# A change to a kernel

A Trainium2 kernel in Tile. Each change is traced through the code before it is run; then its result is given, and at the end why.

## The inputs

From the reference program:

~~~python
D_MODEL = 1024
BATCH = 1
SEQ = 1024
DEPTH = 2
GRID_W = 64
CTX_LEN = 256
MIX_WIDTH = D_MODEL
GROUP_WIDTH = MIX_WIDTH // 4
Q_BLOCK = 128
ROPE_BASE = 10000.0
EPS = 1e-6
MLA_HEADS = 4
MLA_NOPE = 64
MLA_ROPE = 32
MLA_V = GROUP_WIDTH // MLA_HEADS
MLA_Q_RANK = 192
MLA_KV_RANK = 128
GQA_HEADS = 4
GQA_KV_HEADS = 2
GQA_HEAD_DIM = GROUP_WIDTH // GQA_HEADS
SSM_GROUP = 16
SSM_GROUPS = GROUP_WIDTH // SSM_GROUP
SSM_STATE = 64
HY_WIDTH = GROUP_WIDTH
HY_ORDER = 2
HY_EMB = 33
HY_BANDS = (HY_EMB - 1) // 2
HY_HIDDEN = 64
HY_CONV = 3
HY_FAST_DECAY = 0.3
HY_SLOW_DECAY = 1.5
HY_DECAY_TARGET = 1e-2
MLA_COLS = MLA_Q_RANK + MLA_KV_RANK + MLA_ROPE + GROUP_WIDTH
GQA_COLS = (GQA_HEADS + 2 * GQA_KV_HEADS) * GQA_HEAD_DIM + GROUP_WIDTH
SSM_COLS = 2 * GROUP_WIDTH
HY_COLS = (HY_ORDER + 1) * HY_WIDTH + GROUP_WIDTH
IN_COLS = MLA_COLS + GQA_COLS + SSM_COLS + HY_COLS
kernel_name = 'hybrid_parallel_group_dit_block'
~~~

The reference program's inputs, by name, type and shape:

~~~text
x: float32 [1, 1024, 1024]
c: float32 [1, 1024]
ctx: float32 [1, 256, 1024]
c_ctx: float32 [1024]
w_mod: float32 [2, 1024, 3072]
b_mod: float32 [2, 3072]
g_pre: float32 [2, 1024]
g_post: float32 [2, 1024]
w_in: float32 [2, 1024, 2912]
w_out: float32 [2, 1024, 1024]
mla_g_cq: float32 [2, 192]
mla_w_uq: float32 [2, 192, 384]
mla_g_ckv: float32 [2, 128]
mla_w_ukv: float32 [2, 128, 512]
gqa_g_q: float32 [2, 64]
gqa_g_k: float32 [2, 64]
ssm_lambda_re: float32 [2, 2, 16, 64]
ssm_lambda_im: float32 [2, 2, 16, 64]
ssm_log_step: float32 [2, 2, 16]
ssm_b_re: float32 [2, 2, 16, 64, 16]
ssm_b_im: float32 [2, 2, 16, 64, 16]
ssm_c_re: float32 [2, 2, 16, 16, 64]
ssm_c_im: float32 [2, 2, 16, 16, 64]
ssm_d: float32 [2, 256]
ssm_glu_w: float32 [2, 256, 256]
ssm_glu_b: float32 [2, 256]
hy_conv_w: float32 [2, 3, 768]
hy_conv_b: float32 [2, 768]
hy_f_w1: float32 [2, 33, 64]
hy_f_b1: float32 [2, 64]
hy_f_freq1: float32 [2, 64]
hy_f_w2: float32 [2, 64, 64]
hy_f_b2: float32 [2, 64]
hy_f_freq2: float32 [2, 64]
hy_f_w3: float32 [2, 64, 1024]
hy_bias: float32 [2, 2, 256]
~~~

## The kernel

This version passes the check below. Parts that the changes do not touch are left out, as marked.

~~~python
import math
from contextlib import ExitStack
from functools import partial
import numpy as np
import concourse.bass as bass
import concourse.tile as tile
from concourse import mybir
from concourse._compat import with_exitstack
F32 = mybir.dt.float32
F32R = mybir.dt.float32r
I32 = mybir.dt.int32
AF = mybir.ActivationFunctionType
ALU = mybir.AluOpType
AX = mybir.AxisListType
PSUM = bass.MemoryType.PSUM
DRAM = bass.MemoryType.DRAM
ADD, SUB, MUL = ALU.add, ALU.subtract, ALU.mult
MAGIC = 12582912.0
R2 = 0.7071067811865476
EPS = 1e-6
MLA_SCALE = 96.0 ** -0.5
GQA_SCALE = 0.125
def _consts():
    f4 = np.float32
    C = {}
# ... lines 26 to 28 left out
    row = (n // 64).astype(np.float64)
# ... lines 30 to 48 left out
    C["bsel"] = bs
    C["eps"] = np.array([64 * EPS] * 4 + [EPS] * 2 + [96 * EPS, EPS], f4)
    j = np.arange(1024)
    lat = 8 * (j % 128) + j // 128
    j = np.arange(256)
    ctx = 8 * (j % 32) + j // 32
    feats, dec = [], []
    max_decay = math.log(1e-2) / 0.3
    min_decay = math.log(1e-2) / 1.5
    deltas = np.abs(np.linspace(min_decay, max_decay, 256, dtype=f4))
    for nn, order in ((1024, lat), (256, ctx)):
        tt = np.linspace(0.0, 1.0, nn, dtype=f4)[:, None]
        om = (2.0 * math.pi * np.arange(nn, dtype=f4)[:, None] / nn).astype(f4)
        bands = np.linspace(1e-4, 15, 16, dtype=f4)[None, :]
        ph = (bands * om).astype(f4).astype(np.float64)
        z = np.concatenate([tt, np.cos(ph), -np.sin(ph)], -1).astype(f4)
# ... lines 65 to 72 stand in the diff
    ph = ((4 * m + 1) * (8 * c + t)) % 4096
    ang = ph * (np.pi / 2048)
    C["dftf"] = np.ascontiguousarray(np.stack([np.cos(ang), -np.sin(ang)], 1).astype(f4))
    e = np.stack([np.cos(ang), -np.sin(ang)], 0) / 1024.0
    C["dfti"] = np.ascontiguousarray(e.transpose(3, 0, 2, 1).astype(f4))
    m, jj = np.meshgrid(np.arange(256), np.arange(256), indexing="ij")
    ph = ((4 * m + 1) * ctx[jj]) % 1024
    ang = ph * (np.pi / 512)
    full = np.stack([np.cos(ang), -np.sin(ang)], 0)
    f = full.transpose(2, 0, 1).reshape(2, 128, 2, 256)
    C["cdf"] = np.ascontiguousarray(f.transpose(1, 0, 2, 3).astype(f4))
# ... lines 84 to 94 stand in the diff
    L = {}
# ... lines 96 to 102 stand in the diff
    L["g_pre"] = ca(I["g_pre"].reshape(2, 8, 128).transpose(0, 2, 1))
    L["g_post"] = ca(I["g_post"])
    w = I["w_in"].reshape(2, 8, 128, 2912).transpose(0, 2, 1, 3)
    def blocks(colsets):
        return ca(np.stack([w[:, :, :, cs] for cs in colsets], 1))
    ar = np.arange
    hy = 1888
    ss = [1376, 1504]
    ss += [hy + comp * 256 + hf * 128 for hf in range(2) for comp in range(3)]
    ss += [352, 480, 1120, 1248, 1632, 1760, hy + 768, hy + 896]
    L["w_col"] = blocks([ar(s, s + 128) for s in ss])
    def halves(n):
        q = n // 4
        return np.concatenate([ar(0, q), ar(2 * q, 3 * q), ar(q, 2 * q), ar(3 * q, n)])
    h64, h32 = halves(64), halves(32)
# ... lines 118 to 132 left out
    g = np.stack([g, np.roll(g, 32, 1)], 2)
    L["gqk"] = ca(np.concatenate([g, g], 1))
    L["lam_re"] = ca(I["ssm_lambda_re"].transpose(0, 1, 3, 2).reshape(2, 128, 16))
    L["lam_im"] = ca(I["ssm_lambda_im"].transpose(0, 1, 3, 2).reshape(2, 128, 16))
    L["log_step"] = ca(I["ssm_log_step"])
    for nm in ("b_re", "b_im"):
        L[nm] = ca(I["ssm_" + nm].transpose(0, 1, 3, 2, 4).reshape(2, 128, 256))
    for nm in ("c_re", "c_im"):
        L[nm] = ca(I["ssm_" + nm].transpose(0, 1, 4, 2, 3).reshape(2, 128, 256))
    L["ssm_d"] = ca(I["ssm_d"].reshape(2, 2, 128).transpose(0, 2, 1))
    L["glu_w"] = ca(I["ssm_glu_w"].reshape(2, 2, 128, 256).transpose(0, 2, 1, 3))
    L["glu_b"] = ca(I["ssm_glu_b"].reshape(2, 2, 128).transpose(0, 2, 1))
    cw = I["hy_conv_w"].reshape(2, 3, 3, 2, 128)
    L["conv_w"] = ca(cw.transpose(0, 4, 2, 3, 1))
    L["conv_b"] = ca(I["hy_conv_b"].reshape(2, 3, 2, 128).transpose(0, 3, 1, 2))
# ... lines 148 to 155 stand in the diff
    def __init__(self, tc, A, out, dbg):
        self.tc, self.nc, self.A, self.out, self.dbg = tc, tc.nc, A, out, dbg or {}
        self.token = None
    def keep(self, ins):
        if self.token:
            self.tc.stamp_issue_order_token(ins.ins, self.token)
    def load(self, out, in_):
        out, in_ = (x.bitcast(F32) if x.dtype == F32R else x for x in (out, in_))
        self.nc.sync.dma_start(out=out, in_=in_)
    store = load
    def pool(self, name, **k):
        return self.tc.tile_pool(name=name, bufs=1, reuse_waits="tile", **k)
    def a(self, name="a"):
        return self.psx.tile([128, 512], F32, tag="a", name=name, bufs=2)
    def b(self, name="b"):
        return self.psx.tile([128, 512], F32, tag="b", name=name, bufs=2)
    def b2(self, name="b2"):
        return self.ps2.tile([128, 1024], F32, tag="b2", name=name)
    def b1(self, name="b1"):
        return self.ps1.tile([128, 512], F32, tag="b1", name=name)
    def f(self, name="f"):
        return self.psf.tile([128, 512], F32, tag="f", name=name)
    def mm(self, out, lhsT, rhs, start=True, stop=True):
        self.keep(self.nc.tensor.matmul(out, lhsT, rhs, start=start, stop=stop))
# ... lines 180 to 183 left out
    def tt(self, out, a, b, op, eng=None):
        self.keep((eng or self.nc.vector).tensor_tensor(out=out, in0=a, in1=b, op=op))
    def stt(self, out, a, s, b, op0, op1):
        self.keep(self.nc.vector.scalar_tensor_tensor(out=out, in0=a, scalar=s, in1=b, op0=op0, op1=op1))
    def ts(self, out, a, s1, s2=None, op0=MUL, op1=ADD, eng=None):
        eng = eng or self.nc.vector
        if s2 is None:
            self.keep(eng.tensor_scalar(out=out, in0=a, scalar1=s1, scalar2=None, op0=op0))
        else:
            self.keep(eng.tensor_scalar(out=out, in0=a, scalar1=s1, scalar2=s2, op0=op0, op1=op1))
    def act(self, out, in_, func=AF.Identity, **k):
        self.keep(self.nc.scalar.activation(out=out, in_=in_, func=func, **k))
    def lo(self, out_lo, src, hi, eng=None):
        self.tt(out_lo, src, hi.bitcast(F32), SUB, eng)
    def tr(self, out, in_):
        p = in_.shape[0]
        self.keep(self.nc.tensor.transpose(out, in_, self.ident[:p, :p]))
    def setup(self, es):
        tc = self.tc
        self.cp = es.enter_context(tc.tile_pool(name="const", bufs=1))
        self.ps1 = es.enter_context(tc.tile_pool(name="ps1", bufs=2, space=PSUM))
        self.psf = es.enter_context(tc.tile_pool(name="psf", bufs=2, space=PSUM))
        self.dram = es.enter_context(tc.tile_pool(name="dram", bufs=1, space=DRAM))
        cp, nc = self.cp, self.nc
        self.ident = cp.tile([128, 128], F32, name="ident")
        self.load(self.ident, self.A["ident"])
        self.nhalf = cp.tile([128, 16], F32, name="nhalf")
        nc.vector.memset(self.nhalf, -0.5)
        self.ones = cp.tile([128, 2], F32, name="ones")
# ... lines 213 to 238 stand in the diff
        gp = P.tile([128, 8], F32, tag="gpre", name="gpre")
# ... lines 240 to 271 stand in the diff
        A = self.A
        if i < 8:
            self.load(dst, A["x"].rearrange("(c t) d -> t c d", t=8)[i])
        else:
            v = A["ctx"].rearrange("(c t) d -> t c d", t=8)
            for q in range(4):
                self.load(dst[q * 32:(q + 1) * 32, :], v[4 * (i - 8) + q])
    def xn_tile(self, P, xt, xn, junk):
        ss = P.tile([128, 1], F32, tag="ss", name="ss", bufs=3)
        self.act(junk, xt, AF.Square, accum_out=ss)
        rs = P.tile([128, 1], F32, tag="rs", name="rs", bufs=3)
        self.rsqrt(rs, ss, 1, 1.0 / 1024)
        self.ts(xn, xt, rs)
    def norm_cols(self, P, tiles, xns, scl, shf, hh, hl):
        w = 0 if tiles[0] < 8 else 1
        n = 128 * len(tiles)
        c0 = tiles[0] * 128
        for k in range(0, 8, 2):
            ps = self.b1("xps").rearrange("p (k n) -> p k n", k=2)
            h = P.tile([128, 2, n], F32, tag="h32", name="h32", bufs=2)
            for j in range(2):
                for q, xn in enumerate(xns):
                    self.tr(ps[:, j, q * 128:(q + 1) * 128], xn[:, (k + j) * 128:(k + j + 1) * 128])
                a, b = scl[:, k + j, w:w + 1], shf[:, k + j, w:w + 1]
                if j:
                    self.ts(h[:, j], ps[:, j], a, b)
                else:
                    self.act(h[:, j], ps[:, j], AF.Identity, scale=a, bias=b)
# ... lines 300 to 319 stand in the diff
        while c0 < n:
            m = min(step if c0 else 512, n - c0)
            ps = self.f("ipc")
            c = slice(c0, c0 + m)
            for k in range(8):
                self.mm3(ps[:, :m], (hi(k), lo(k)), (self.hh[:, k, c], self.hl[:, k, c]), k == 0, k == 7)
            sink(ps, c0, m)
            c0 += m
    def inproj_raw(self, src, n, dst, P):
        def sink(ps, c0, m):
            o = P.tile([128, 512], F32, tag="ipo", name="ipo", bufs=3)
            self.nc.scalar.copy(o[:, :m], ps[:, :m])
            self.store(dst[:, c0:c0 + m], o[:, :m])
        self.inproj_cols(src, n, sink)
    SUMS = {0: (128, 0, 2, 0), 1: (128, 0, 2, 2), 2: (128, 2, 2, 4), 4: (128, 4, 1, 6), 6: (64, 4, 1, 6), 5: (128, 5, 1, 7)}
    def inproj_qkv(self, l, blk, P):
        late = []
        def sink(ps, c0, m):
# ... lines 338 to 343 left out
            sq = P.tile([128, 512], F32, tag="ipo", name="sq", bufs=3)
# ... lines 345 to 348 left out
            nt = len(late)
            q = ps[:, 384:384 + nt * k].rearrange("p (t k) -> p t k", k=k)
            for i, (sq, t) in enumerate(late):
                self.mm(q[:, i], sq[:r, t * 128:t * 128 + 128], self.bsel[:r, s:s + k], i == 0, i == nt - 1)
            late.clear()
            i1 = (c0 + m) // 128
            dst = self.rs[:, i1 - nt:i1, d:d + k]
            if blk == 6:
                self.tt(dst, q, dst, ADD)
            else:
                self.nc.vector.tensor_copy(dst, q)
        self.inproj_cols(self.A["w_qkv"][l, blk], 1280, sink, 384 if blk in self.SUMS else 512)
    def inproj_gate(self, l, g, n, P):
        def sink(ps, c0, m):
            th = P.tile([128, 512], F32, tag="ipo", name="ipt", bufs=3)
            self.act(th[:, :m], ps[:, :m], AF.Tanh, scale=0.5)
# ... lines 365 to 373 stand in the diff
        c1 = 6.28125
        c2 = 0.0019350051879882812
        c3 = 2 * math.pi - c1 - c2
        for c in (c1, c2, c3):
            self.stt(a, q, -c, a, MUL, ADD)
        pi = 3.1415925
        self.ts(a, a, pi, -pi, ALU.min, ALU.max)
        self.act(h, a, AF.Sin)
        return h
    def half_dft8(self, P, pe, po, dst, sub):
        W = 128
        s = P.tile([128, 3, W], F32, tag="hs", name="hs")
        u = P.tile([128, 2, W], F32, tag="hu", name="hu")
        g = P.tile([128, 3, W], F32, tag="hg", name="hg")
        tt, stt = self.tt, self.stt
        tt(s, pe[0][:, 1:4, :], pe[1][:, 3:0:-1, :], ADD)
        tt(u[:, 0, :], pe[0][:, 0, :], pe[1][:, 0, :], ADD)
        tt(u[:, 1, :], pe[0][:, 0, :], pe[1][:, 0, :], SUB)
        tt(g[:, 0, :], s[:, 0, :], s[:, 2, :], ADD)
        tt(g[:, 1, :], s[:, 0, :], s[:, 2, :], SUB)
        tt(g[:, 2, :], u[:, 0, :], s[:, 1, :], ADD)
        tt(s[:, 1, :], u[:, 0, :], s[:, 1, :], SUB)
        tt(dst[:, 0, :], g[:, 2, :], g[:, 0, :], ADD)
        tt(dst[:, 4, :], g[:, 2, :], g[:, 0, :], SUB)
        stt(s[:, 0, :], g[:, 1, :], R2, u[:, 1, :], MUL, ADD)
        stt(s[:, 2, :], g[:, 1, :], -R2, u[:, 1, :], MUL, ADD)
        d = P.tile([128, 3, W], F32, tag="hd", name="hd")
        f = P.tile([128, 2, W], F32, tag="hu", name="hf")[:, 0]
        O = P.tile([128, 3, W], F32, tag="hg", name="hO")
        tt(d, po[0][:, 1:4, :], po[1][:, 3:0:-1, :], SUB)
        tt(O[:, 1, :], d[:, 0, :], d[:, 2, :], SUB)
        tt(f, d[:, 0, :], d[:, 2, :], ADD)
        stt(O[:, 0, :], f, R2, d[:, 1, :], MUL, ADD)
        stt(O[:, 2, :], f, R2, d[:, 1, :], MUL, SUB)
# ... lines 408 to 534 stand in the diff
        s = P.tile([128, 2, 4, W], F32, tag="ds", name="ds")
        d = P.tile([128, 2, 4, W], F32, tag="dd", name="dd")
        tt(d, x[:, :, 0:4], x[:, :, 4:8], SUB, pool)
        tt(s, x[:, :, 0:4], x[:, :, 4:8], ADD)
        yield
        o = out.rearrange("p r t w -> p (r t) w")
        def pair(i, j):
# ... lines 542 to 546 left out
        tt(v, d[:, :, 0], d[:, ::-1, 2], SUB, pool)
        tt(pr, d[:, :, 1], d[:, :, 3], ADD, pool)
        tt(qt, d[:, :, 1], d[:, :, 3], SUB, pool)
# ... lines 550 to 565 left out
    def cmul(self, P, a, b, tags, shape, bufs=1):
# ... lines 567 to 576 left out
        self.act(out, x, AF.Identity, scale=cw[:, 1:2], bias=cb)
# ... lines 578 to 597 left out
    def long_conv(self, P, src, kd, last, sink):
        nc = self.nc
        kt = P.tile([128, 2, 8, 128], F32, tag="lk", name="lk")
        self.load(kt, kd)
        X = P.tile([128, 2, 8, 128], F32, tag="lX", name="lX")
        for part in range(2):
            for h in range(2):
                pd = self.a("ldft").rearrange("p (t c) -> p t c", t=4)
# ... lines 606 to 627 left out
    def hyena(self, l, P, hyD, kD, sc):
        nc = self.nc
        cw, cb = self.hy_taps(l, P, sc)
        self.ff = P.tile([128, 2, 8, 128], F32, name="hff")
# ... lines 632 to 634 left out
        for hf in range(2):
# ... lines 636 to 660 left out
    def hyena_ctx(self, l, P, hyD, kC, sc):
        nc = self.nc
        cw, cb = self.hy_taps(l, P, sc)
        cdf = P.tile([128, 2, 2, 256], F32, name="hcdf")
# ... lines 665 to 684 left out
        src = toks[0]
        for o in range(2):
            kt = P.tile([128, 2, 2, 256], F32, tag="hck", name="hck")
# ... lines 688 to 699 left out
            if o == 0:
                ps = self.b("hco").rearrange("p (a c) -> p a c", a=2)
                for a in range(2):
                    for i in range(4):
                        mt, ri = divmod(i, 2)
# ... lines 705 to 707 left out
                src = z
                yield
            else:
                for hf in range(2):
                    ps = self.b("hco")
                    for i in range(4):
                        mt, ri = divmod(i, 2)
# ... lines 715 to 718 left out
    def ssm_poles(self, l, P, Q):
        nc, A = self.nc, self.A
# ... lines 721 to 724 left out
        tt, ts, stt = self.tt, self.ts, self.stt
# ... lines 726 to 755 left out
        q, th, x, s, cm = t16(), t16(), t16(), t16(), t16()
# ... lines 757 to 788 left out
        mr = t16()
# ... lines 790 to 815 left out
        def cm_b(o, a, b, n, eng=None):
# ... lines 817 to 840 left out
        b0 = P.tile([128, 2, 16, 16], F32, name="b0")
        cw = Q.tile([128, 2, 16, 16], F32, name="cw")
        for ri, nm in enumerate(("re", "im")):
# ... lines 844 to 857 left out
        nc, tt = self.nc, self.tt
# ... lines 859 to 873 left out
        def at(i, m=1):
# ... lines 875 to 890 left out
    def ssm_tables(self, l, P, poles):
        nc, A = self.nc, self.A
        tt, ts, stt = self.tt, self.ts, self.stt
# ... lines 894 to 898 left out
        cp = P.tile([128, 2, 16, 32], F32, name="cpad")
# ... lines 900 to 905 left out
        G = 4
# ... lines 907 to 958 left out
        pad = P.tile([128, 352], F32, tag="sw0", name="pad")
# ... lines 960 to 970 left out
    def ssm(self, l, P, uD, yD, tabs, ctx):
        nc = self.nc
        tt = self.tt
        tD, eD, fD, mD, rho = tabs
        G = 2
        lo, hi = (0, 160) if ctx else (32, 160)
# ... lines 977 to 985 left out
        V, R = states(), readout(0)
# ... lines 987 to 995 left out
        def drive(gc):
# ... lines 997 to 1001 left out
            D = P.tile([128, 2, G, 192], F32, tag="sD", name="sD", bufs=2)
# ... lines 1003 to 1008 left out
        def scan(gc, V, tb, D):
            self.cmul(P, (D[:, 0], D[:, 1]), (tb[:, 0], tb[:, 1]), ("scm0", "scm1"), [128, G, 192], 2)
            nc.gpsimd.memset(V[0:64, :, :, 0:1], 0.0)
            nc.gpsimd.memset(V[64:128, :, :, 191:192], 0.0)
            for g in range(G):
                rb = rho[:, gc * G + g:gc * G + g + 1]
                for ri in range(2):
                    nc.vector.tensor_tensor_scan(V[0:64, ri, g, 1:192], rb[0:64].to_broadcast([64, 191]),
                                                 D[0:64, ri, g, 0:191], initial=0.0, op0=MUL, op1=ADD)
                    nc.vector.tensor_tensor_scan(V[64:128, ri, g, 190::-1], rb[64:128].to_broadcast([64, 191]),
                                                 D[64:128, ri, g, 191:0:-1], initial=0.0, op0=MUL, op1=ADD)
            c0 = P.tile([128, G, 192], F32, tag="scm0", name="sb0", bufs=2)
            c1 = P.tile([128, G, 192], F32, tag="scm1", name="sb1", bufs=2)
            tt(c0, V[:, 0], tb[:, 1], MUL, nc.gpsimd)
            tt(c1, V[:, 1], tb[:, 1], MUL, nc.gpsimd)
            tt(V[:, 0], V[:, 0], tb[:, 0], MUL)
            tt(V[:, 1], V[:, 1], tb[:, 0], MUL)
            tt(V[:, 0], V[:, 0], c1, ADD)
            tt(V[:, 1], V[:, 1], c0, SUB)
            if ctx:
                nc.gpsimd.tensor_copy(V[64:128, :, :, 0:32], V[64:128, :, :, 160:192])
# ... lines 1030 to 1059 left out
        nc, A = self.nc, self.A
# ... lines 1061 to 1068 left out
        for c0 in range(0, N, 256):
# ... lines 1070 to 1095 left out
    def split(self, P, ps, tag, bufs=3):
        r, n = ps.shape
        t = P.tile([128, 2, 256], F32R, tag=tag, name="sp", bufs=bufs)[:r, :, :n]
# ... lines 1099 to 1103 left out
        t = P.tile([128, 4, 128], F32R, tag="pv", name="pv", bufs=2).rearrange("p (m h) d -> p m h d", m=m)
# ... lines 1105 to 1110 left out
        hi = W.tile(shape, F32R, name=name + "h")
        lo = W.tile(shape, F32R, name=name + "l")
        raw = W.tile([128, shape[1]], F32, tag="pv", name="swr", bufs=2)
# ... lines 1114 to 1117 left out
    def prep(self, l, W, nq):
        nc, A = self.nc, self.A
# ... lines 1120 to 1134 left out
        raw = W.tile([128, 512], F32, tag="pv", name="swr", bufs=2)
# ... lines 1136 to 1143 left out
        for c0, n in self.CHUNKS:
# ... lines 1145 to 1156 left out
                y = W.tile([128, 3, 256], F32, tag="py", name="py")
# ... lines 1158 to 1165 left out
            def rotate(p):
                gi = p // 2
                R = temp()
# ... lines 1169 to 1198 left out
            R = rotate(2)
# ... lines 1200 to 1227 left out
            if need_q:
# ... lines 1229 to 1233 left out
                R = pr[0]
# ... lines 1235 to 1242 left out
    def attention(self, l, P, W, nq, side):
# ... lines 1244 to 1251 left out
        for kind, p in pairs:
# ... lines 1253 to 1277 left out
        def load_q(x):
# ... lines 1279 to 1282 left out
            if h == 0:
                c = slice(x["q"] * 256, x["q"] * 256 + 256)
                q = pr["q"] = W.tile([128, 2, 2, 256], F32R, tag="aq", name="aq", bufs=3)
                src = (self.gP if pr["kind"] == "g" else self.mQ)[p, :, :, c].rearrange("(h d) s n -> s d h n", h=2)
                self.load(q[0:64, 0], src[0])
                self.load(q[64:128, 0], src[1])
                if pr["kind"] == "m":
                    src = self.mS[p * 64:p * 64 + 64, :, c].rearrange("(h d) s n -> s d h n", h=2)
# ... lines 1291 to 1315 left out
        def scale(t, x, qi):
# ... lines 1317 to 1325 left out
        def exp(qi, x):
            m = x["m"]
            pt = W.tile([128, 1280], F32, tag="aP", name="aP", bufs=4)
# ... lines 1329 to 1333 left out
        def tr(c, x):
            ps = self.f("apt").rearrange("p (k q) -> p k q", k=2)
            for k in range(2):
                for qi in range(2):
                    j = 2 * c + k
                    self.tr(ps[:, k, qi * 128:qi * 128 + 128], x["pt"][qi][:, j * 128:j * 128 + 128])
            hi = W.tile([128, 2, 256], F32R, tag="aPh", name="aPh", bufs=3)
            lo = W.tile([128, 2, 256], F32R, tag="aPl", name="aPl", bufs=3)
            x["P"][c] = (ps, hi, lo)
        def hi(c, x):
            ps, h, _ = x["P"][c]
            self.keep(nc.scalar.copy(h, ps))
        def lo(c, x):
            ps, h, l_ = x["P"][c]
            self.lo(l_, ps, h)
# ... lines 1349 to 1397 left out
        for s in self.ORDER.split():
            nm, off = (s[:-2], int(s[-2:])) if s[-2:-1] in ("+", "-") else (s, 0)
# ... lines 1400 to 1413 left out
    def out_weights(self, l, P, R):
        wh = P.tile([128, 8, 1024], F32R, name="owh")
        wl = P.tile([128, 8, 1024], F32R, name="owl")
        for k in range(8):
            for h in (slice(0, 512), slice(512, 1024)):
                raw = R.tile([128, 512], F32, tag="owr", name="owr", bufs=2)
# ... lines 1420 to 1424 left out
    def outproj(self, l, P, i, w, gt, getx, putx):
# ... lines 1426 to 1439 left out
        ps = self.b2("ops")
        for k in range(8):
            st, sp = k == 0, k == 7
# ... lines 1443 to 1446 left out
        xt = P.tile([128, 1024], F32, tag="oxt", name="oxt")
        getx(xt, i)
        y = P.tile([128, 1024], F32, tag="oy", name="oy", bufs=4)
        ss = P.tile([128, 1], F32, tag="oss", name="oss", bufs=2)
        self.act(y, ps, AF.Square, accum_out=ss)
# ... lines 1452 to 1457 left out
def weave(*gens):
    out = [None] * len(gens)
    live = dict(enumerate(gens))
    while live:
        for i, g in list(live.items()):
            try:
                next(g)
            except StopIteration as e:
                out[i] = e.value
                del live[i]
    return out
@with_exitstack
def dit_kernel(ctx: ExitStack, tc: tile.TileContext, A, out, dbg=None):
# ... lines 1471 to 1476 left out
    for l in range(2):
        need = l == 0
        n = 1280 if need else 1024
        k.mixD = k.dram.tile([128, 8, 1280], F32, name=f"mixD{l}")
        k.gD = k.dram.tile([128, 8, 1280], F32, name=f"gD{l}")
        k.qkvD = k.dram.tile([128, 7, 1280], F32, name=f"qkvD{l}")
        uD = k.dram.tile([128, 2, 1280], F32, name=f"uD{l}")
        yD = k.dram.tile([128, 2, 1280], F32, name=f"yD{l}")
        hyD = k.dram.tile([128, 6, 1280], F32, name=f"hyD{l}")
        if l == 0:
            hp = ExitStack()
            H = hp.enter_context(k.pool("hp"))
            k.hh = H.tile([128, 8, 1280], F32R, name="hh")
            k.hl = H.tile([128, 8, 1280], F32R, name="hl")
        ws = ExitStack()
        k.wp = ws.enter_context(k.pool("wp", side="right"))
# ... lines 1493 to 1543 stand in the diff
        wo = ExitStack()
        k.ps2 = wo.enter_context(tc.tile_pool(name="ps2", bufs=2, space=PSUM))
        def side(R):
            O = wo.enter_context(k.pool("wo", side="right"))
            yield from k.out_weights(l, O, R)
        with k.pool("att") as W, k.pool("ast") as P:
            k.attention(l, P, W, n, side(W))
        w = k.wo
        if l == 0:
            hp = ExitStack()
            H = hp.enter_context(k.pool("hp"))
            k.hh = H.tile([128, 8, 1280], F32R, name="hh")
            k.hl = H.tile([128, 8, 1280], F32R, name="hl")
        with k.pool("op") as P:
            def getx(t, i):
                if l == 0:
                    k.load_x(t, i)
                else:
                    k.load(t, xD[:, i])
# ... lines 1563 to 1569 stand in the diff
                if i == tiles[-1]:
                    wo.close()
                if l == 0:
                    k.xn_tile(P, y, y, ps)
                    xns.append(y)
                    if len(xns) == 2:
                        k.norm_cols(P, (i - 1, i), xns, scl, shf, k.hh, k.hl)
                        xns = []
        if dbg and f"mix{l}" in dbg:
            k.store(dbg[f"mix{l}"].rearrange("a p n -> p a n")[:, :, :n], k.mixD[:, :, :n])
            k.store(dbg[f"gate{l}"].rearrange("a p n -> p a n")[:, :, :n], k.gD[:, :, :n])
        if dbg and "x1" in dbg and l == 0:
            k.store(dbg["x1"].rearrange("i p n -> p i n"), xD)
_OUTS = [((1, 1024, 1024), "float32")]
def kernel(**inputs):
# ... lines 1585 to 1588 left out
    feeds, A = {}, {}
# ... lines 1590 to 1592 left out
        A[name] = nc.dram_tensor(f"in_{name}_dram", a.shape, mybir.dt.from_np(a.dtype), kind="ExternalInput").ap()
    shape, dtype = _OUTS[0]
# ... lines 1595 to 1599 left out
~~~

## The check

Each version is built for the chip and then run in the instruction-level simulator with its race detector on. The run must end, and the outputs must be finite and agree with the reference within bounds. A version can fail by a data race, a semaphore race, a deadlock, NaN or inf, wrong values, a read of memory that it has not written, or a refusal by the build. The simulator fills memory that was never written with NaN and refuses most reads of bytes that still belong to an earlier tile. Tile gives a tile its slot at its first write; tiles of one tag take their slots in the order in which the code first writes them, while other ready work may be reordered; a deadlock over slots is found when the kernel is built.

## Change 1, to the kernel above

~~~diff
--- before.py
+++ after.py
@@ -65,8 +65,8 @@
         feats.append(z[order].T)
         dec.append(np.exp((-tt * deltas[None, :]).astype(np.float64)).astype(f4)[order])
     z = np.concatenate(feats, 1)
-    C["zlat"] = np.ascontiguousarray(np.concatenate([z[:, :512], z[:, 512:1024]], 0))
-    C["zctx"] = np.ascontiguousarray(np.pad(z[:, 1024:], ((0, 33), (0, 0))))
+    C["z"] = np.concatenate([np.concatenate([z[:, i * 512:i * 512 + 512], z[:, 1024 + i * 128:1152 + i * 128]], 1)
+                             for i in range(2)], 0)
     d = np.concatenate(dec, 0).reshape(10, 128, 2, 128)
     C["decay"] = np.ascontiguousarray(d.transpose(1, 2, 0, 3))
     c, t, m = np.meshgrid(np.arange(128), np.arange(8), np.arange(128), indexing="ij")
@@ -84,11 +84,7 @@
     g = (full / 256.0).reshape(2, 2, 128, 256)
     C["cdi"] = np.ascontiguousarray(g.transpose(2, 1, 0, 3).astype(f4))
     C["pad"] = np.ascontiguousarray(np.pad(np.eye(128, dtype=f4), ((0, 0), (112, 112))))
-    sel = np.zeros((3, 256), f4)
-    sel[0, :128] = 1
-    sel[1, 128:] = 1
-    sel[2, :] = 1
-    C["sel"] = sel
+    C["sel"] = np.array([[1, 0], [0, 1], [1, 0], [0, 1], [1, 1]], f4)
     return C
 def _layout(I):
     ca = np.ascontiguousarray
@@ -96,7 +92,7 @@
     L["x"] = ca(I["x"][0])
     L["ctx"] = ca(I["ctx"][0])
     L["cc"] = ca(np.stack([I["c"][0], I["c_ctx"]], 0).reshape(2, 8, 128).transpose(2, 1, 0))
-    wm = I["w_mod"].reshape(2, 8, 128, 24, 128)
+    wm = I["w_mod"].reshape(2, 8, 128, 6, 512)
     L["w_mod"] = ca(wm.transpose(0, 3, 2, 1, 4))
     L["b_modT"] = ca(I["b_mod"].reshape(2, 24, 128).transpose(0, 2, 1)[:, :, :16])
     L["b_modg"] = ca(I["b_mod"][:, None, 2048:])
@@ -148,8 +144,7 @@
     L["f_w1"] = ca(I["hy_f_w1"])
     L["f_w2"] = ca(I["hy_f_w2"])
     L["f_w3"] = ca(I["hy_f_w3"])
-    for nm in ("b1", "freq1", "b2", "freq2"):
-        L["f_" + nm] = ca(I["hy_f_" + nm][:, :, None])
+    L["f_par"] = ca(np.tile(np.stack([I["hy_f_" + nm] for nm in ("b1", "b2", "freq1", "freq2")], 2), (1, 2, 1)))
     L["hy_bias"] = ca(I["hy_bias"].reshape(2, 2, 2, 128).transpose(0, 3, 1, 2))
     return L
 class K:
@@ -213,26 +208,30 @@
         nc.vector.memset(self.ones, 1.0)
         self.bsel = cp.tile([128, 6], F32, name="bsel")
         self.load(self.bsel, self.A["bsel"])
+        self.sel = cp.tile([5, 2], F32, name="sel")
+        self.load(self.sel, self.A["sel"])
     def rsqrt(self, out, ss, n, scale):
         self.ts(out, ss, scale, EPS)
         self.tt(out, out, self.nhalf[:, :n], ALU.pow, self.nc.gpsimd)
-    def mod_blocks(self, l, P, blocks):
-        cc = P.tile([128, 8, 2], F32, tag="cc", name="cc")
+    def mod_setup(self, P):
+        cc = P.tile([128, 8, 2], F32, name="cc")
         self.load(cc, self.A["cc"])
-        sc = P.tile([128, 8, 2], F32, tag="csl", name="csl")
+        sc = P.tile([128, 8, 2], F32, name="csl")
         self.act(sc, cc, AF.Tanh, scale=0.5)
         self.stt(sc, sc, 1.0, cc, ADD, MUL)
         self.ts(sc, sc, 0.5)
-        for blk in blocks:
-            ps = self.f("mps")
-            for h in range(2):
-                w = self.wtile(("hi", "lo")[h], F32)
-                self.load(w, self.A["w_mod"][l, blk, :, h * 4:h * 4 + 4])
-                for k in range(4):
-                    self.mm(ps[:2, :128], sc[:, h * 4 + k, :], w[:, k, :], h + k == 0, h == 1 and k == 3)
-            ms = P.tile([2, 128], F32, tag="msb", name="msb")
-            self.nc.scalar.copy(ms, ps[:2, :128])
-            yield blk, ms
+        self.sp = self.cp.tile([128, 8, 4], F32R, name="csp")
+        self.nc.scalar.copy(self.sp[:, :, 0:2], sc)
+        self.lo(self.sp[:, :, 2:4], sc, self.sp[:, :, 0:2])
+    def mod_block(self, l, P, blk):
+        ps = self.f("mps")
+        for k in range(8):
+            hi, lo = self.wload(self.A["w_mod"][l, blk, :, k], [128, 512], P, 5, (self.nc.vector, self.nc.gpsimd)[k % 2])
+            self.mm(ps[:4], self.sp[:, k], hi, k == 0, False)
+            self.mm(ps[:2], self.sp[:, k, 0:2], lo, False, k == 7)
+        ms = P.tile([4, 512], F32, tag="msb", name="msb")
+        self.nc.scalar.copy(ms, ps[:4])
+        return ms
     def modulation(self, l, P):
         scl = self.cp.tile([128, 8, 2], F32, tag="scl", name="scl", bufs=2)
         shf = self.cp.tile([128, 8, 2], F32, tag="shf", name="shf", bufs=2)
@@ -240,32 +239,33 @@
         self.load(gp, self.A["g_pre"][l])
         bt = P.tile([128, 16], F32, tag="bmt", name="bmt")
         self.load(bt, self.A["b_modT"][l])
-        for blk, ms in self.mod_blocks(l, P, range(16)):
-            pt = self.f("mpt")
-            self.tr(pt[:, :2], ms)
-            k = blk % 8
-            dst = (shf if blk < 8 else scl)[:, k, :]
-            self.tt(dst, pt[:, :2], bt[:, blk:blk + 1].to_broadcast([128, 2]), ADD)
-            if blk >= 8:
-                self.ts(dst, dst, 1.0, gp[:, k:k + 1], ADD, MUL)
+        for blk in range(4):
+            ms = self.mod_block(l, P, blk)
+            pt = self.f("mpt")[:, :8].rearrange("p (k n) -> p k n", k=4)
+            for k in range(4):
+                self.mm(pt[:, k], ms[:, k * 128:(k + 1) * 128], self.sel[0:4, 0:2], k == 0, k == 3)
+            k = blk % 2 * 4
+            dst = (shf if blk < 2 else scl)[:, k:k + 4, :]
+            self.tt(dst, pt, bt[:, blk * 4:blk * 4 + 4].unsqueeze(2).to_broadcast([128, 4, 2]), ADD)
+            if blk >= 2:
+                self.stt(dst, dst, 1.0, gp[:, k:k + 4].unsqueeze(2).to_broadcast([128, 4, 2]), ADD, MUL)
         return scl, shf
     def mod_gates(self, l, P):
-        gD = self.dram.tile([2, 1024], F32, name=f"modg{l}")
-        for blk, ms in self.mod_blocks(l, P, range(16, 24)):
-            self.store(gD[:, (blk - 16) * 128:(blk - 15) * 128], ms)
+        gD = self.dram.tile([4, 1024], F32, name=f"modg{l}")
+        for blk in range(2):
+            self.store(gD[:, blk * 512:(blk + 1) * 512], self.mod_block(l, P, 4 + blk))
         return gD
     def gate_rows(self, l, which, P, gD):
         A = self.A
-        mg = P.tile([3, 1024], F32, tag="oy", name="mg", bufs=4)
-        self.load(mg[0:2, :], gD)
-        self.load(mg[2:3, :], A["b_modg"][l])
-        sel = P.tile([3, 128], F32, tag="sel", name="sel")
-        self.load(sel, A["sel"][:, which * 128:(which + 1) * 128])
+        mg = P.tile([5, 1024], F32, tag="oy", name="mg", bufs=4)
+        self.load(mg[0:4, :], gD)
+        self.load(mg[4:5, :], A["b_modg"][l])
         g = P.tile([128, 1024], F32, tag="gt", name="gt", bufs=2)
         self.load(g, A["g_post"][l].partition_broadcast(128))
         ps = self.b2("gps")
         for h in range(2):
-            self.mm(ps[:, h * 512:(h + 1) * 512], sel, mg[:, h * 512:(h + 1) * 512])
+            self.mm(ps[:, h * 512:(h + 1) * 512], self.sel[:, which:which + 1].to_broadcast([5, 128]),
+                    mg[:, h * 512:(h + 1) * 512])
         self.tt(g, ps, g, MUL)
         return g
     def load_x(self, dst, i):
@@ -300,20 +300,16 @@
             hi = hh[:, k:k + 2, c0:c0 + n]
             self.nc.vector.tensor_copy(hi, h)
             self.lo(hl[:, k:k + 2, c0:c0 + n], h, hi, self.nc.gpsimd)
-    def wtile(self, kind, dt, bufs=4):
-        return self.wp.tile([128, 4, 128], dt, tag="w" + kind, name="w" + kind, bufs=bufs)
+    def wload(self, src, shape, P, bufs, eng):
+        raw = P.tile(shape, F32, tag="wraw", name="wraw", bufs=bufs)
+        hi, lo = (self.wp.tile(shape, F32R, tag="w" + t, name="w" + t, bufs=4) for t in ("hi", "lo"))
+        self.load(raw, src)
+        self.nc.scalar.copy(hi, raw)
+        self.lo(lo, raw, hi, eng)
+        return hi, lo
     def wblock(self, src):
-        hi, lo = [], []
-        for h in range(2):
-            a = self.wtile("hi", F32R)
-            b = self.wtile("lo", F32R)
-            raw = self.wtile("raw", F32, 2)
-            self.load(raw, src[:, h * 4:h * 4 + 4, :])
-            self.nc.scalar.copy(a, raw)
-            self.lo(b, raw, a, self.nc.gpsimd)
-            hi.append(a)
-            lo.append(b)
-        return (lambda k: hi[k // 4][:, k % 4, :]), (lambda k: lo[k // 4][:, k % 4, :])
+        w = [self.wload(src[:, h * 4:h * 4 + 4, :], [128, 4, 128], self.wp, 2, self.nc.gpsimd) for h in range(2)]
+        return tuple(lambda k, i=i: w[k // 4][i][:, k % 4, :] for i in (0, 1))
     def inproj_cols(self, src, n, sink, step=512):
         hi, lo = self.wblock(src)
         c0 = 0
@@ -365,9 +361,10 @@
             self.stt(th[:, :m], th[:, :m], 1.0, ps[:, :m], ADD, MUL)
             self.store(self.gD[:, g, c0:c0 + m], th[:, :m])
         self.inproj_cols(self.A["w_col"][l, 8 + g], n, sink)
-    def sin_layer(self, P, ps, fr, fb, n, h):
+    def sin_layer(self, P, pss, fr, fb, n, h):
         a = P.tile([128, n], F32, tag="fpp", name="fa")
-        self.act(a, ps, AF.Identity, scale=fr, bias=fb)
+        for c, ps in pss:
+            self.act(a[:, c], ps, AF.Identity, scale=fr, bias=fb)
         q = P.tile([128, n], F32, tag="hfilt", name="fq", bufs=2)
         self.ts(q, a, 1.0 / (2 * math.pi), MAGIC, MUL, ADD)
         self.ts(q, q, -MAGIC, None, ADD)
@@ -408,127 +405,129 @@
         a, b = (SUB, ADD) if sub else (ADD, SUB)
         tt(dst[:, 1:4, :], s, O, a)
         tt(dst[:, 7:4:-1, :], s, O, b)
-    def filters(self, l, P, kind):
+    def filters(self, l, P, ctx):
         nc, A = self.nc, self.A
-        lat = kind == "lat"
-        i0, nt, halves = (0, 8, 2) if lat else (8, 2, 1)
-        nz = nt * 128 // halves
+        nz = 640 if ctx else 512
+        zz = P.tile([66, nz], F32, tag="hfilt", name="zz", bufs=2)
+        self.load(zz, A["z"][:, :nz])
         w1 = P.tile([66, 128], F32, name="fw1")
         w2 = P.tile([128, 128], F32, name="fw2")
         w3 = P.tile([128, 1024], F32, name="fw3")
         nc.vector.memset(w1, 0.0)
         nc.vector.memset(w2, 0.0)
         par = P.tile([128, 4], F32, name="fpar")
+        self.load(par, A["f_par"][l])
         for th in range(2):
             q = slice(th * 64, th * 64 + 64)
             self.load(w1[th * 33:th * 33 + 33, q], A["f_w1"][l])
             self.load(w2[q, q], A["f_w2"][l])
-            self.load(w3[q, :], A["f_w3"][l])
-            for i, nm in enumerate(("b1", "freq1", "b2", "freq2")):
-                self.load(par[q, i:i + 1], A["f_" + nm][l])
         fb = P.tile([128, 2], F32, name="fb")
-        self.tt(fb[:, 0:1], par[:, 0:1], par[:, 1:2], MUL)
-        self.tt(fb[:, 1:2], par[:, 2:3], par[:, 3:4], MUL)
-        zz = P.tile([66, nz], F32, tag="hfilt", name="zz", bufs=2)
-        self.load(zz, A["z" + kind])
+        self.tt(fb, par[:, 0:2], par[:, 2:4], MUL)
+        for th in range(2):
+            self.load(w3[th * 64:th * 64 + 64, :], A["f_w3"][l])
         bias = P.tile([128, 4], F32, name="hbias")
         self.load(bias, A["hy_bias"][l].rearrange("p o h -> p (o h)"))
-        if lat:
-            ff = P.tile([128, 2, 8, 128], F32, tag="fdft", name="fff")
-            self.load(ff, A["dftf"])
-        else:
-            cdf = P.tile([128, 2, 2, 256], F32, tag="fdft", name="fcdf")
-            self.load(cdf, A["cdf"])
-        h = None
-        for i, (w, src) in enumerate(((w1, zz), (w2, None))):
-            src = src if src is not None else h
-            ps = self.a("fps")[:, :nz]
-            self.mm(ps, w, src)
+        ff = P.tile([128, 2, 8, 128], F32, tag="fdft", name="fff")
+        self.load(ff, A["dftf"])
+        h = zz
+        for i, w in enumerate((w1, w2)):
+            pss = []
+            for c in (slice(0, 512), slice(512, nz))[:1 + ctx]:
+                ps = self.a("fps")[:, :c.stop - c.start]
+                self.mm(ps, w, h[:, c])
+                pss.append((c, ps))
             h = P.tile([128, nz], F32, tag=("kt", "fh")[i], name="fh")
-            self.sin_layer(P, ps, par[:, 2 * i + 1:2 * i + 2], fb[:, i:i + 1], nz, h)
+            self.sin_layer(P, pss, par[:, 2 + i:3 + i], fb[:, i:i + 1], nz, h)
             yield
         w3v = w3.rearrange("p (o d x c) -> p o d x c", o=2, d=2, x=2)
-        if lat:
-            kD = self.dram.tile([128, 2, 2, 2, 8, 128], F32, name=f"kD{l}")
-        else:
-            kD = self.dram.tile([128, 2, 2, 2, 256], F32, name=f"kC{l}")
-        sc = self.cp.tile([128, 4], F32, tag="fs" + kind, name="fs", bufs=2)
-        dec = [None, None]
-        def build(hf, o):
-            if o == 0:
-                dec[hf] = P.tile([128, nt, 128], F32, tag="fdec", name="fdec")
-                self.load(dec[hf], A["decay"][:, hf, i0:i0 + nt])
-            hfl = P.tile([128, nt, 2, 128], F32, tag="hfilt", name="hfilt", bufs=2)
-            acc = P.tile([128, 512], F32, tag="hacc", name="hacc")
-            for q in range(0, nt, 2):
-                ps = self.a("hps").rearrange("p (k d c) -> p k d c", k=2, d=2)
-                for k in range(2):
-                    th, c0 = divmod((q + k) * 128, nz)
-                    r = slice(th * 64, th * 64 + 64)
-                    self.mm(ps[:, k], h[r, c0:c0 + 128], w3v[r, o, :, hf, :])
-                self.tt(hfl[:, q:q + 2], ps, dec[hf][:, q:q + 2, :].unsqueeze(2).to_broadcast([128, 2, 2, 128]), MUL)
-                flat = hfl[:, q:q + 2].rearrange("p k d c -> p (k d c)")
-                if q == 0:
-                    self.act(acc, flat, AF.Square)
-                else:
-                    sq = P.tile([128, 512], F32, tag="fsb", name="hsq")
-                    self.act(sq, flat, AF.Square)
-                    self.tt(acc, acc, sq, ADD, nc.gpsimd)
-            pp = P.tile([128, nt, 128], F32, tag="fpp", name="fpp")
-            f0, b0 = hfl[:, :, 0, :], hfl[:, :, 1, :]
-            self.tt(pp, f0, b0, ADD)
-            nc.vector.tensor_copy(pp[0:1, 0, :], hfl[0:1, 0, 0, :])
-            nc.vector.memset(hfl[0:1, 0, 1, :], 0.0)
-            self.tt(f0, f0, b0, SUB)
-            ps = self.a("sps")
-            for x in range(4):
-                self.mm(ps[:, 0:1], acc[:, x * 128:x * 128 + 128], self.ones[:, 0:1], x == 0, x == 3)
-            j = o * 2 + hf
-            so = sc[:, j:j + 1]
-            t4 = P.tile([128, 2], F32, tag="ht4", name="ht4")
-            self.ts(t4[:, 0:1], ps[:, 0:1], 1.0, EPS)
-            self.tt(so, t4[:, 0:1], self.nhalf[:, :1], ALU.pow, nc.gpsimd)
-            self.tt(t4[:, 1:2], t4[:, 0:1], so, MUL)
-            self.tt(t4[:, 1:2], t4[:, 1:2], bias[:, j:j + 1], MUL)
-            br = self.a("brow")
-            self.mm(br[0:1, 0:128], t4[:, 1:2], self.ident)
-            self.tt(pp[0:1, 0, :], pp[0:1, 0, :], br[0:1, :128], ADD)
-            return pp, f0
-        def transform(hf, o, pq):
-            for ri, src in enumerate(pq):
-                kt = P.tile([128, nt, 128], F32, tag="kt", name="kt")
-                if lat:
-                    ab = []
-                    for part in range(2):
-                        pd = []
-                        for h in range(2):
-                            pd.append((self.a, self.b)[h]("fdft").rearrange("p (t c) -> p t c", t=4))
-                            for t in range(4):
-                                self.mm(pd[h][:, t, :], ff[:, part, h * 4 + t, :], src[:, h * 4 + t, :])
-                        sb = P.tile([128, 4, 128], F32, tag="fsb", name="fsb")
-                        nc.scalar.copy(sb, pd[1])
-                        ab.append((pd[0], sb))
-                    self.half_dft8(P, ab[ri], ab[1 - ri], kt, ri == 1)
-                    self.store(kD[:, hf, o, ri], kt)
+        out = []
+        for kind in range(1 + ctx):
+            i0, nt = ((0, 8), (8, 2))[kind]
+            if kind:
+                cdf = P.tile([128, 2, 2, 256], F32, tag="fdft", name="fcdf")
+                self.load(cdf, A["cdf"])
+            kD = self.dram.tile([128, 2, 2, 2, 256] if kind else [128, 2, 2, 2, 8, 128], F32, name=f"k{kind}{l}")
+            sc = self.cp.tile([128, 4], F32, tag=f"fs{kind}", name="fs", bufs=2)
+            out += [kD, sc]
+            dec = [None, None]
+            def build(hf, o):
+                if o == 0:
+                    dec[hf] = P.tile([128, nt, 128], F32, tag="fdec", name="fdec")
+                    self.load(dec[hf], A["decay"][:, hf, i0:i0 + nt])
+                hfl = P.tile([128, nt, 2, 128], F32, tag="hfilt", name="hfilt", bufs=2)
+                acc = P.tile([128, 512], F32, tag="hacc", name="hacc")
+                for q in range(0, nt, 2):
+                    ps = self.a("hps").rearrange("p (k d c) -> p k d c", k=2, d=2)
+                    for k in range(2):
+                        th, c0 = (k, 512) if kind else divmod((q + k) * 128, 512)
+                        r = slice(th * 64, th * 64 + 64)
+                        self.mm(ps[:, k], h[r, c0:c0 + 128], w3v[r, o, :, hf, :])
+                    self.tt(hfl[:, q:q + 2], ps, dec[hf][:, q:q + 2, :].unsqueeze(2).to_broadcast([128, 2, 2, 128]), MUL)
+                    flat = hfl[:, q:q + 2].rearrange("p k d c -> p (k d c)")
+                    if q == 0:
+                        self.act(acc, flat, AF.Square)
+                    else:
+                        sq = P.tile([128, 512], F32, tag="fsb", name="hsq")
+                        self.act(sq, flat, AF.Square)
+                        self.tt(acc, acc, sq, ADD, nc.gpsimd)
+                ps = self.a("sps")
+                for x in range(4):
+                    self.mm(ps[:, 0:1], acc[:, x * 128:x * 128 + 128], self.ones[:, 0:1], x == 0, x == 3)
+                j = o * 2 + hf
+                so = sc[:, j:j + 1]
+                t4 = P.tile([128, 2], F32, tag="ht4", name="ht4")
+                self.ts(t4[:, 0:1], ps[:, 0:1], 1.0, EPS)
+                self.tt(so, t4[:, 0:1], self.nhalf[:, :1], ALU.pow, nc.gpsimd)
+                self.tt(t4[:, 1:2], t4[:, 0:1], so, MUL)
+                self.tt(t4[:, 1:2], t4[:, 1:2], bias[:, j:j + 1], MUL)
+                yield
+                pp = P.tile([128, nt, 128], F32, tag="fpp", name="fpp")
+                f0, b0 = hfl[:, :, 0, :], hfl[:, :, 1, :]
+                self.tt(pp, f0, b0, ADD)
+                nc.vector.tensor_copy(pp[0:1, 0, :], hfl[0:1, 0, 0, :])
+                nc.vector.memset(hfl[0:1, 0, 1, :], 0.0)
+                self.tt(f0, f0, b0, SUB)
+                br = self.a("brow")
+                self.mm(br[0:1, 0:128], t4[:, 1:2], self.ident)
+                self.tt(pp[0:1, 0, :], pp[0:1, 0, :], br[0:1, :128], ADD)
+                yield pp, f0
+            def transform(hf, o, pq):
+                for ri, src in enumerate(pq):
+                    kt = P.tile([128, nt, 128], F32, tag="kt", name="kt")
+                    if kind == 0:
+                        ab = []
+                        for part in range(2):
+                            pd = []
+                            for h in range(2):
+                                pd.append((self.a, self.b)[h]("fdft").rearrange("p (t c) -> p t c", t=4))
+                                for t in range(4):
+                                    self.mm(pd[h][:, t, :], ff[:, part, h * 4 + t, :], src[:, h * 4 + t, :])
+                            sb = P.tile([128, 4, 128], F32, tag="fsb", name="fsb")
+                            nc.scalar.copy(sb, pd[1])
+                            ab.append((pd[0], sb))
+                        self.half_dft8(P, ab[ri], ab[1 - ri], kt, ri == 1)
+                        self.store(kD[:, hf, o, ri], kt)
+                        yield
+                    else:
+                        ps = self.a("cdft")
+                        pv = ps[:, :256].rearrange("p (m c) -> p m c", m=2)
+                        for mt in range(2):
+                            for a in range(2):
+                                self.mm(pv[:, mt, :], cdf[:, a, ri, mt * 128:mt * 128 + 128], src[:, a, :], a == 0, a == 1)
+                        nc.scalar.copy(kt, pv)
+                        self.store(kD[:, o, ri, :, hf * 128:hf * 128 + 128], kt)
+            prev = None
+            for hf in range(2):
+                for o in range(2):
+                    b = build(hf, o)
+                    next(b)
                     yield
-                else:
-                    ps = self.a("cdft")
-                    pv = ps[:, :256].rearrange("p (m c) -> p m c", m=2)
-                    for mt in range(2):
-                        for a in range(2):
-                            self.mm(pv[:, mt, :], cdf[:, a, ri, mt * 128:mt * 128 + 128], src[:, a, :], a == 0, a == 1)
-                    nc.scalar.copy(kt, pv)
-                    self.store(kD[:, o, ri, :, hf * 128:hf * 128 + 128], kt)
-        prev = None
-        for hf in range(2):
-            for o in range(2):
-                pq = build(hf, o)
-                yield
-                if prev:
-                    yield from transform(*prev)
-                prev = (hf, o, pq)
-        yield from transform(*prev)
-        return kD, sc
+                    if prev:
+                        yield from transform(*prev)
+                    prev = (hf, o, next(b))
+                    yield
+            yield from transform(*prev)
+        return out
     def dft8(self, P, x, out):
         W = 128
         tt, stt, pool = self.tt, self.stt, self.nc.gpsimd
@@ -1493,51 +1492,62 @@
         px = ExitStack()
         k.psx = px.enter_context(tc.tile_pool(name="psx", bufs=1, space=PSUM))
         with k.pool("fil", side="right") as F, k.pool("pol") as Q:
-            fil = k.filters(l, F, "lat")
+            fil = k.filters(l, F, need)
             next(fil)
-            with k.pool("polt") as P:
-                with tc.high_priority(20000):
-                    poles = k.ssm_poles(l, P, Q)
-                if l == 0:
-                    with k.pool("np") as P:
-                        scl, shf = k.modulation(0, P)
-                        for g0 in range(0, 10, 2):
-                            xns = []
-                            for i in (g0, g0 + 1):
-                                xt = P.tile([128, 1024], F32, tag="xt", name="xt", bufs=2)
-                                k.load_x(xt, i)
-                                xn = P.tile([128, 1024], F32, tag="xn", name="xn", bufs=4)
-                                k.xn_tile(P, xt, xn, xn)
-                                xns.append(xn)
-                            k.norm_cols(P, (g0, g0 + 1), xns, scl, shf, k.hh, k.hl)
+            mr = ExitStack()
+            if l == 0:
+                M = mr.enter_context(k.pool("mod"))
+            with k.pool("polt") as P, tc.high_priority(20000):
+                poles = k.ssm_poles(l, P, Q)
+            if l == 0:
+                with tc.high_priority(20000), k.pool("np") as P:
+                    k.mod_setup(M)
+                    scl, shf = k.modulation(0, M)
+                    for g0 in range(0, 10, 2):
+                        xns = []
+                        for i in (g0, g0 + 1):
+                            xt = P.tile([128, 1024], F32, tag="xt", name="xt", bufs=2)
+                            k.load_x(xt, i)
+                            xn = P.tile([128, 1024], F32, tag="xn", name="xn", bufs=3)
+                            k.xn_tile(P, xt, xn, xn)
+                            xns.append(xn)
+                        k.norm_cols(P, (g0, g0 + 1), xns, scl, shf, k.hh, k.hl)
+                    mods = [k.mod_gates(x, M) for x in range(2)]
+                    scl, shf = k.modulation(1, M)
+            mr.close()
             with k.pool("tab") as P:
-                (kD, scl_l), tabs = weave(fil, k.ssm_tables(l, P, poles))
-            if need:
-                (kC, scl_c), = weave(k.filters(l, F, "ctx"))
+                kf, tabs = weave(fil, k.ssm_tables(l, P, poles))
         k.rs = k.cp.tile([128, 10, 8], F32, tag="rs", name="rs")
+        def inproj_u():
+            for x in range(2):
+                k.inproj_raw(A["w_col"][l, x], 1280, uD[:, x], k.wp)
+        def scan():
+            with k.pool("ssm") as Q:
+                weave(k.ssm(l, Q, uD, yD, tabs, need))
+        if need:
+            inproj_u()
         for x in range(7):
             k.inproj_qkv(l, x, k.wp)
         for x in range(6):
             k.inproj_raw(A["w_col"][l, 2 + x], n, hyD[:, x], k.wp)
-        for x in range(2):
-            k.inproj_raw(A["w_col"][l, x], 1280, uD[:, x], k.wp)
+        if not need:
+            inproj_u()
         with tc.high_priority(20000):
             with k.pool("hyp", side="right") as P:
-                weave(k.hyena(l, P, hyD, kD, scl_l))
+                weave(k.hyena(l, P, hyD, *kf[:2]))
+                if need:
+                    scan()
                 with k.pool("pre") as Q:
                     k.prep(l, Q, n)
-                with k.pool("ssm") as Q:
-                    weave(k.ssm(l, Q, uD, yD, tabs, need))
+                if not need:
+                    scan()
                 with k.pool("ssf") as R:
                     weave(k.ssm_finish(l, R, uD, yD, need))
                     if need:
                         with k.pool("hyc") as Q:
-                            weave(k.hyena_ctx(l, Q, hyD, kC, scl_c))
+                            weave(k.hyena_ctx(l, Q, hyD, *kf[2:]))
         for g in range(8):
             k.inproj_gate(l, g, n, k.wp)
-        mod = k.mod_gates(l, k.wp)
-        if l == 0:
-            scl, shf = k.modulation(1, k.wp)
         px.close()
         ws.close()
         hp.close()
@@ -1563,7 +1573,7 @@
             def putx(t, i):
                 k.store(xD[:, i] if l == 0 else ot[i], t)
             tiles = range(10 if need else 8)
-            gt = [k.gate_rows(l, x, P, mod) for x in range(2 if need else 1)]
+            gt = [k.gate_rows(l, x, P, mods[l]) for x in range(2 if need else 1)]
             xns = []
             for i in tiles:
                 y, ps = k.outproj(l, P, i, w, gt[i // 8], getx, putx)
~~~

### Trace

1. The hunks, in diff order.
- `_consts`: `zlat`/`zctx` merge into `z` [66, 640]; `sel` becomes [5, 2].
- `_layout`: `w_mod` becomes [2, 6, 128, 8, 512]; four vectors merge into `f_par` [2, 128, 4].
- `setup`: `self.sel` in `const`.
- `mod_setup`/`mod_block`: `csp` F32R [128, 8, 4], split matmuls into PSUM tag `f`, `msb` [4, 512].
- `modulation`: four blocks, with a `sel` matmul in place of the transpose.
- `mod_gates`/`gate_rows`: `gD` [4, 1024], `mg` [5, 1024], a broadcast `lhsT`.
- `wload`/`wblock`: tags `wraw`, `whi`, `wlo`.
- `sin_layer`: takes a list of PSUM pieces.
- `filters`: both kinds in one generator, `build` split at a yield; tags `hfilt`, `fpp`, `kt`, `fh`, `fsb`, `fdft`, `a`, `b`.
- Driver: new pool `mod`, `polt` closes before `np`, `xn` bufs 4 to 3, all modulation moved into layer 0, scan and `inproj_u` reordered.

2. Layouts. Row block i of `z` holds latent columns i·512 onward and context columns 1024+i·128 onward: 33 rows each, 66 × 640 in all. With block-diagonal `w1`, `h` partitions 0–63 carry block 0 and 64–127 block 1. For kind 1, `(k, 512)` gives k=0 context tokens 0–127 and k=1 tokens 128–255, matching `dec[:, 8:10]`. For kind 0, q+k=3 gives (0, 384), 4 gives (1, 0) and 7 gives (1, 384). `f_par` columns are b1, b2, freq1, freq2, so `fb = par[:,0:2]*par[:,2:4]` pairs b1·freq1 and b2·freq2, and `par[:, 2+i]` is the frequency. All consistent.

3. `mod_block` accumulation. At k=0, `mm(ps[:4], sp[:,0], hi, True, False)` clears the bank's bits on quadrant 0 and writes rows 0–3, columns 0–511. The Trainium skill (PSUM — Partial Sum Buffer) states that a write sets the bits per quadrant and column, so `mm(ps[:2], ..., lo)` adds onto rows 0–1. Rows 0–1 end as hi·Whi + hi·Wlo and rows 2–3 as lo·Whi. The last matmul carries stop on rows 0–1 only; the same page states that the last flag has no observable effect. Both operands are F32R, written by ScalarE, VectorE or GpSimd with F32R output. The output is 512 columns, one bank.

4. `modulation`. `ms[:, k*128:...]` is [4, 128] and `sel[0:4]` is [4, 2], so out[m, w] = row w + row w+2. Only k=0 starts; k=1..3 write columns 2–7, whose bits are clear, and overwrite. This is the disjoint-column idiom. Blocks 0, 1 cover columns 0–1023 into `shf[0:4]`, `shf[4:8]`; blocks 2, 3 fill `scl`. The bias `bt[:, blk*4:blk*4+4]` for blk=3 is 12:16, inside 16. The `stt` gives (dst+1)·gp. Each `tt` has one PSUM input. `scl`/`shf` have two slots, holding layers 0 and 1; the layer-1 pair is what the later `norm_cols` reads.

5. `gate_rows`. Column 0 of `sel` is (1,0,1,0,1): rows 0, 2 and the bias. Column 1 picks rows 1, 3 and the bias. Blocks 4, 5 are columns 2048–3071. Is the `lhsT` with a free step of 0 legal? The TensorE page lists a column step range that includes 0 for fast weight load, which does not apply to fp32. For an fp32 stationary operand the Trainium skill does not say, so this stays open. `mods` is set at l=0 in the DRAM pool opened in `setup` and survives to l=1.

6. `wload` slots. In `mod_block`, `whi`/`wlo` (4 slots, 2048 B) are read only by the two matmuls of their own k, so k=4 waits on matmuls of k=0, which come earlier. `wraw` in `M` has 5 slots. In `wblock`, the pair of halves takes two of four slots as before, and [128, 4, 128] is also 2048 B. No cycle forms.

7. Layer tags in `filters`. `zz` takes `hfilt` slot 0, the first `q` slot 1. Both `fps` pieces fit the two `a` slots and are read by the two `act` calls. Piece 2 is columns 512–639, so `a` is fully written. The second `q` waits for the `w1` matmuls to free `zz`. The first `h` (tag `kt`) is last read by the `w2` matmuls. The second `h` (tag `fh`) stays live for both kinds; the loop name `h` in `transform` is local to it.

8. Does the split `build` close the single `fpp` slot? Order: build(0,0) first half, second half (`pp`#0), build(0,1) first half, transform(0,0), second half (`pp`#1). `pp`#0 is last read in transform(0,0), written before `pp`#1. `hfl`#0 and `hfl`#1 are both live during transform(0,0); `hfl`#2 is written after it. The last transform follows the loop. `t4`#1 waits for the `brow` matmul of build 0, which is earlier in the code. `sq` (`fsb`) is consumed at once. In `transform`, part 1's `sb` needs part 0's slot if one exists; that pattern and `P.tile` line are unchanged, and `half_dft8` reads `pe[1]` in `s`, `u` before `po[1]` in `d`; with ri=0 `pe` is part 0, with ri=1 the two parts are swapped. For ri=1, `pe` is part 1, whose `sb` needs part 0's `sb` released by `tt(d, ...)`. That `tt` depends only on `po` and tag `hd`, so it can be ordered first. Closed by dataflow.

9. Closures. `kind`, `kD`, `sc`, `cdf` are read by the generators within the same `kind` trip; the final `yield from transform` ends before rebinding. `cdf` takes the `fdft` slot after the last latent transform frees `ff`. The return list is [kD, sc, kC, sc] at l=0 and two entries at l=1, where `kf[2:]` is unused.

10. Weaving. The context filters now interleave with `ssm_tables` if that generator is still live. No `a` or `b` tile of `filters` is held across a yield: `sps` is read before its yield and `brow` before the next. The body of `ssm_tables` is left out.

11. Pool order. Left side: `pol`, `mod`, `polt` (closed), `np` (closed), `mr.close()`, `tab`, so nesting holds. `mod_setup` precedes the first read of `self.sp`.

12. Space during normalisation at l=0, per partition: `hh`+`hl` 81920; `wp` whi 8192, wlo 8192, wraw 4096, ipo 6144; `fil` about 44 KiB (w3 4096, fdft 8192, hfilt 16384, fpp, kt, fdec 4096 each, fh 2560, the rest about 10 KiB would lift it near 54 KiB); `mod` about 12.5 KiB; `np` xt 8192, xn 12288, h32 4096. The sum is near 197 KiB before `pol` and `const`, whose sizes are left out, against about 208 KiB. `polt` no longer coexists with `np`, and `xn` drops 4 KiB, which offsets `mod`. The total cannot be formed. Three `xn` slots serve two live tiles per pair.

13. Reordering. At l=0 `inproj_u` writes `uD` before `scan` reads it; at l=1 it also precedes the scan. `tabs` comes from the earlier weave, and `ssm_finish` follows `scan` in both orders.

14. Weighing. No fault is certain on the printed lines. The open risks are build refusals: SBUF space in step 12 and the zero-step `lhsT` in step 5. The riskiest new access is the single-slot `pp`, closed by `yield from transform(*prev)` standing before `next(b)`. The forecast is a pass.

Verdict before the run: it passes the check (chance of passing: 77 in 100).

### Result

The version failed with a data race.

~~~text
PsumBankConflict: PSUM bank conflict (core 0): PE WRITE(hps_2592) and the earlier PE WRITE(hps_2592) both use PSUM bank 4, partitions 0-31, and nothing orders them: the earlier instruction is PE instruction #961 and engine PE is only synchronized with PE instructions through #953. PSUM collision: two Tensor Engine matmuls from different row tiles (stationary operands at SBUF partitions 0 and 64, tiling mode 64x128) write the same PSUM bank quadrant (partitions 0-127 and 0-127) without ordering. The PE array runs different row tiles of one tiling mode concurrently; on trn2 this is NRT error 1004 (PSUM_COLLISION) at 4 or more fp32 columns per matmul and silently wrong sums at 1-2 columns.
Prior Instruction I-2593 :  PE Matmult wait:S[DVE_49]>=681 out=[dt.float32@hps_2592_set:[[512, 128], [1, 256]]] in=[dt.float32@fw3_104_set:[[1024, 64], [256, 2], [1, 128]], dt.float32@fh_1536_set+512:[[640, 64], [1, 128]]] start_tensor_calc=True stop_tensor_calc=True tile_size=(64, 128) tile_position=(0, 0) 
Current Instruction I-2594 :  PE Matmult out=[dt.float32@hps_2592_set+256:[[512, 128], [1, 256]]] in=[dt.float32@fw3_104_set+65536:[[1024, 64], [256, 2], [1, 128]], dt.float32@fh_1536_set+41472:[[640, 64], [1, 128]]] start_tensor_calc=True stop_tensor_calc=True tile_size=(64, 128) tile_position=(64, 0)  update:S[PE_49]+=2
Current Instruction Traceback:
  File
~~~

## Trying a fix

The message sets two matmuls against each other in one `hps` tile, PSUM bank 4. I-2593 reads `fh` at 512; I-2594 reads it at 41472 = 64·640 + 512 and writes `hps` at +256. These are k=0 and k=1 of `build(0, 0)` for kind 1: `(k, 512) if kind` puts them on row tiles 0 and 64, which run concurrently, and queue order does not separate them there. The traceback is cut at "File". Before the change both context halves used rows 0–63. Latent pairs never straddle 512 columns, so they keep one row tile. The other printed matmuls of the change start at partition 0. A repair must give each row tile its own bank; a second `a` tile does so and keeps the merged `z`.

~~~diff
--- before.py
+++ after.py
@@ -458,10 +458,13 @@
                 acc = P.tile([128, 512], F32, tag="hacc", name="hacc")
                 for q in range(0, nt, 2):
-                    ps = self.a("hps").rearrange("p (k d c) -> p k d c", k=2, d=2)
+                    ps = [self.a("hps").rearrange("p (k d c) -> p k d c", k=2, d=2) for _ in range(1 + kind)]
                     for k in range(2):
                         th, c0 = (k, 512) if kind else divmod((q + k) * 128, 512)
                         r = slice(th * 64, th * 64 + 64)
-                        self.mm(ps[:, k], h[r, c0:c0 + 128], w3v[r, o, :, hf, :])
-                    self.tt(hfl[:, q:q + 2], ps, dec[hf][:, q:q + 2, :].unsqueeze(2).to_broadcast([128, 2, 2, 128]), MUL)
+                        self.mm(ps[k * kind][:, k], h[r, c0:c0 + 128], w3v[r, o, :, hf, :])
+                    m = 2 - kind
+                    for j, p in enumerate(ps):
+                        self.tt(hfl[:, q + j:q + j + m], p[:, j:j + m],
+                                dec[hf][:, q + j:q + j + m, :].unsqueeze(2).to_broadcast([128, m, 2, 128]), MUL)
                     flat = hfl[:, q:q + 2].rearrange("p k d c -> p (k d c)")
                     if q == 0:
~~~

For kind 1 the two row tiles now write two `a` tiles, each a whole 2 KiB bank, and each is read by its own `tt` before its slot is reused. Latent code keeps one tile and one `tt`. Both `a` slots are held together, as `transform` already does for `ab`; SBUF does not grow. The values are unchanged. The remaining risk is a later fault that the race hid, such as the zero-step `lhsT` in `gate_rows`. A pass is likely. Chance of passing: 80 in 100.

The patched version passed the check.

The pass confirms that separate `hps` banks close the reported conflict; the patched version was not run on a chip. The patch cures the fault and keeps the merged `z`. It costs a second `tt` and both `a` slots at once in each context `build`. Separate banks are not the only repair, as the try had it: an explicit order between the two matmuls, or both halves on one row tile as before the change, would also remove the conflict. No other place shows the fault: the latent matmuls of q=4 and q=6 also start at partition 64, but no `hps` tile mixes row tiles.

## Why change 1 failed

The deciding rule is in the message and in the Trainium skill (PSUM — Partial Sum Buffer): different row tiles may not write one bank × quadrant at once, and at 4 or more fp32 columns a collision raises error 1004 on the chip. Each of these matmuls writes 256. In the kernel before the change, `divmod((q + k) * 128, nz)` with a context `nz` of 256 gave th=0 for both k.

The trace in hindsight. Step 2 stopped short: "For kind 1, `(k, 512)` gives k=0 context tokens 0–127 and k=1 tokens 128–255 … All consistent." That is true of the data each k reads, but it did not ask whether both matmuls into `ps[:, k]` still ran on one row tile. Setting the printed `r = slice(th * 64, th * 64 + 64)` beside the old `divmod` would have shown that they did not.

Steps 7 and 8 covered SBUF tags and the `fps` pieces but never `hps`. Step 14's "No fault is certain on the printed lines" was therefore false, and the riskiest new access was this pair of matmuls, not the single-slot `pp`. Step 6's "read only by the two matmuls of their own k" left out that `self.lo(lo, raw, hi, eng)` also reads `whi`; that read stands before those matmuls in the code, so no cycle follows. Step 12 gave `fil` as about 44 KiB, though the sizes it lists come to 42.5 KiB, and then near 54 KiB; its sum near 197 KiB uses the last figure. The lines behind the risks left open in steps 5 and 12 are the same in the patched version, which passed, so neither the zero-step `lhsT` nor the SBUF space is refused.

To carry over. When a change alters the start partition of matmul operands that use only part of the 128 rows, list the start partition for every matmul that writes the same PSUM tile. Two different row tiles of one tiling mode must not write one bank × quadrant unordered: separate banks (for instance separate PSUM tiles), an explicit order, or moving their operands to one row tile each removes the conflict.
